# A change to a kernel

A Trainium2 kernel in Tile. Each change is traced through the code before it is run; then its result is given, and at the end why.

## The inputs

From the reference program:

~~~python
D_MODEL = 1024
BATCH = 1
SEQ = 256
DEPTH = 2
CHUNK = 64
N_MEM = 256
ROPE_THETA = 10000.0
LN_EPS = 1e-5
POOL_GROUPS = 4
POOL_GROUP_DIM = 128
POOL_WINDOWS = (2, 4, 8, 16)
POOL_WIDTH = POOL_GROUPS * POOL_GROUP_DIM
ATT_HEADS = 8
ATT_HEAD_DIM = 64
ATT_WIDTH = ATT_HEADS * ATT_HEAD_DIM
IDX_HEADS = 8
IDX_HEAD_DIM = 64
TOPK_MAX = 256
Q_BLOCK = 128
MEM_HEADS = 4
MEM_HEAD_DIM = 128
MEM_WIDTH = MEM_HEADS * MEM_HEAD_DIM
N_BRANCH = 3
BRANCH_WIDTH = 512
IN_WIDTHS = (POOL_WIDTH, ATT_WIDTH, ATT_WIDTH, ATT_WIDTH, IDX_HEADS * IDX_HEAD_DIM,
             IDX_HEAD_DIM, IDX_HEADS, MEM_WIDTH, N_BRANCH * D_MODEL)
D_IN = sum(IN_WIDTHS)
N_EXPERTS = 16
N_GROUPS = 4
EXPERTS_PER_GROUP = N_EXPERTS // N_GROUPS
TOP_K_EXPERTS = 2
GROUP_SCORE_TOPK = 2
D_EXPERT = 512
MOE_BLOCK = 128
DN_ALPHA = (2 * DEPTH) ** 0.25
DN_BETA = (8 * DEPTH) ** -0.25
kernel_name = 'hybrid_pool_dsa_mem_moe_deepnorm'
_drawn_inputs = setup_inputs
def setup_inputs(seed: int = 0) -> dict:
    key = jax.random.key(seed)
    ks = jax.random.split(key, 20)
    f32 = jnp.float32
    nrm = lambda k, shape, scale: jax.random.normal(k, shape, f32) * scale
    return {
        'x': nrm(ks[0], (BATCH, SEQ, D_MODEL), 1.0),
        'mem': nrm(ks[1], (BATCH, N_MEM, D_MODEL), 1.0),
        'positions': jnp.broadcast_to(jnp.arange(SEQ, dtype=jnp.int32)[None], (BATCH, SEQ)),
        'w_in': nrm(ks[2], (DEPTH, D_MODEL, D_IN), D_MODEL ** -0.5),
        'b_in': nrm(ks[3], (DEPTH, D_IN), 0.02),
        'pool_w': nrm(ks[4], (DEPTH, POOL_GROUPS, POOL_GROUP_DIM, POOL_GROUP_DIM), POOL_GROUP_DIM ** -0.5),
        'pool_scale': 1.0 + nrm(ks[5], (DEPTH, POOL_WIDTH), 0.02),
        'w_mem_kv': nrm(ks[6], (DEPTH, D_MODEL, 2 * MEM_WIDTH), D_MODEL ** -0.5),
        'w_br': nrm(ks[7], (DEPTH, N_BRANCH, BRANCH_WIDTH, D_MODEL), DN_BETA * BRANCH_WIDTH ** -0.5),
        'w_out': nrm(ks[8], (DEPTH, D_MODEL, D_MODEL), DN_BETA * D_MODEL ** -0.5),
        'ln1_g': 1.0 + nrm(ks[9], (DEPTH, D_MODEL), 0.02),
        'ln1_b': nrm(ks[10], (DEPTH, D_MODEL), 0.02),
        'w_router': nrm(ks[11], (D_MODEL, N_EXPERTS), D_MODEL ** -0.5),
        'router_bias': nrm(ks[12], (N_EXPERTS,), 0.01),
        'w1': nrm(ks[13], (DEPTH, N_EXPERTS, D_MODEL, D_EXPERT), D_MODEL ** -0.5),
        'w3': nrm(ks[14], (DEPTH, N_EXPERTS, D_MODEL, D_EXPERT), D_MODEL ** -0.5),
        'w2': nrm(ks[15], (DEPTH, N_EXPERTS, D_EXPERT, D_MODEL), DN_BETA * D_EXPERT ** -0.5),
        'ln2_g': 1.0 + nrm(ks[16], (DEPTH, D_MODEL), 0.02),
        'ln2_b': nrm(ks[17], (DEPTH, D_MODEL), 0.02),
    }
def setup_inputs(seed=0):
    import zlib
    import numpy as np
    out = dict(_drawn_inputs(seed))
    spreads = {}
    factors = {'b_in': 3.962, 'pool_scale': 6.046}
    for name, (base, spread) in spreads.items():
        noise = np.random.default_rng([zlib.crc32(name.encode()), seed]).standard_normal(out[name].shape)
        drawn = base * np.exp(spread * noise) if base else spread * noise
        out[name] = __import__('jax').numpy.asarray(drawn.astype(out[name].dtype))
    for name, factor in factors.items():
        out[name] = (out[name] * factor).astype(out[name].dtype)
    return out
~~~

## The kernel

This version passes the check below. Parts that the changes do not touch are left out, as marked.

~~~python
import math
from contextlib import ExitStack
import numpy as np
import concourse.bacc as _bacc
import concourse.bass as bass
import concourse.tile as tile
from concourse import mybir
from concourse.bass_utils import run_bass_kernel_spmd
F32 = mybir.dt.float32
F32R = mybir.dt.float32r
BF = mybir.dt.bfloat16
I32 = mybir.dt.int32
U32 = mybir.dt.uint32
AF = mybir.ActivationFunctionType
OP = mybir.AluOpType
AX = mybir.AxisListType
PSUM = bass.MemoryType.PSUM
D = 1024
T = 256
NL = 2
NE = 16
CAP = 64
ALPHA = float((2 * NL) ** 0.25)
EPS = 1e-5
WINDOWS = (2, 4, 8, 16)
LOOK = 2
BACK = 2.0
POLL = 2
GLIM = 2.6
VLIM = 1.0
TOL = 0.0
HOOK = None
C_ID, C_RK, C_I4, C_SGN, C_INVF, C_N = 0, 128, 192, 196, 197, 198
P_BC, P_PS, P_LN, P_RB, P_N = 0, 90, 98, 162, 178
L_WR, L_FIX, L_ONE, L_TRI, L_N = 0, 128, 192, 320, 448
B_IQ, B_Q, B_K, B_MQ, B_U, B_G, B_IKW, NB = 0, 4, 8, 12, 16, 20, 44, 45
class Clock:
    WAIT = 0.15
    SAME = {"P": 0.0, "V": 0.12, "A": 0.12, "G": 0.12}
    def __init__(self):
        self.c = {e: 0.0 for e in "PVAG"}
        self.w, self.r, self.banks, self.psum = {}, {}, {}, set()
    @staticmethod
    def _key(a):
        ap = a.ap
        lo = a.offset % ap[0][0]
        return a.tensor.name, lo, lo + sum((c - 1) * st for st, c in ap[1:]) + 1
    @staticmethod
    def _size(a):
        n = 1
        for _, c in a.ap[1:]:
            n *= c
        return n
    def when(self, a, e):
        n, lo, hi = self._key(a)
        return max([t + (self.WAIT if by != e else self.SAME[e]) for l, h, t, by in self.w.get(n, ()) if l < hi and lo < h], default=0.0)
    def now(self, e):
        return max(self.c[e], self.c["P"])
    def alloc(self, tag, bufs, t):
        b = self.banks.setdefault(tag, [None] * bufs)
        old = b[-bufs]
        n = t.tensor.name
        b.append(n)
        self.psum.add(n)
        self.w[n] = [(0, 1 << 20, self.r.get(old, 0.0), "")]
        return t
    def bank(self, tag, k):
        b = self.banks.get(tag)
        if b is None:
            return 0.0
        bufs = {"pj": 2, "at": 4, "tr": 2}[tag]
        return max(self.r.get(b[len(b) - bufs + i], 0.0) for i in range(k))
# ... lines 73 to 89 left out
    def add(self, e, outs, ins, kind):
        t = self.c[e]
        for a in ins + outs:
            t = max(t, self.when(a, e))
        t += self.cost(e, outs, ins, kind)
        self.c[e] = t
        for a in ins:
            n = a.tensor.name
            self.r[n] = max(self.r.get(n, 0.0), t)
        for a in outs:
            n, lo, hi = self._key(a)
            self.w[n] = [x for x in self.w.get(n, ()) if not (lo <= x[0] and x[1] <= hi)] + [(lo, hi, t, e)]
class Engine:
    def __init__(self, eng, key, clock):
        self.eng, self.key, self.clock = eng, key, clock
    def __getattr__(self, kind):
        f = getattr(self.eng, kind)
        def call(*args, **kw):
            aps = [a for a in args if hasattr(a, "tensor")]
            outs = [kw[k] for k in ("out", "accum_out") if k in kw]
            if "out" not in kw:
                outs.insert(0, aps.pop(0))
            ins = aps + [v for k, v in kw.items() if k not in ("out", "accum_out") and hasattr(v, "tensor")]
            self.clock.add(self.key, outs, ins, kind)
            r = f(*args, **kw)
            if HOOK is not None:
                HOOK(r, self.key, self.clock.c[self.key], outs[0].tensor.name)
            return r
        return call
def body(tc, out, xT, xtok, memT, pos, cst, par, lay, pw, vb, lnr, wi, wik, wm, wb, wo, w1, w3, w2):
# ... lines 120 to 122 left out
    V, S, G, PE = (Engine(e, k, clk) for e, k in ((nc.vector, "V"), (nc.scalar, "A"), (nc.gpsimd, "G"), (nc.tensor, "P")))
    ctx.enter_context(tc.manual_schedule())
    cp = ctx.enter_context(tc.tile_pool(name="cp", bufs=1))
    slots = ctx.enter_context(tc.tile_pool(name="slots", bufs=1))
    sm = ctx.enter_context(tc.tile_pool(name="sm", bufs=2))
    ps = ctx.enter_context(tc.tile_pool(name="ps", bufs=2, space=PSUM))
    def pj(name):
        return clk.alloc("pj", 2, ps.tile([128, 512], F32, name=name, tag="pj", bufs=2))
    def at(name):
        return clk.alloc("at", 4, ps.tile([128, 512], F32, name=name, tag="at", bufs=4))
    def tr(name):
        return clk.alloc("tr", 2, ps.tile([128, 512], F32, name=name, tag="tr", bufs=2))
    NH = 24
# ... lines 136 to 141 left out
    def take(name, shape, dt=F32):
        assert fl_, (name, sorted(held))
        h = fl_.pop(0)
        held[name] = h
        return slots.tile(shape, dt, name=name, tag=h)
    def again(slot, name, shape, dt=F32):
        return slots.tile(shape, dt, name=name, tag=held[slot])
    def pump():
        while nxt[0] < len(stream) and fl_ and len(live) < limit[0]:
            key, shape, src = stream[nxt[0]]
            t = take("ck_" + "_".join(map(str, key)), shape)
            if key == (NL - 1, "w2", NE // 2 - 1, 3):
                for n in range(2):
                    nc.sync.dma_start(t[:, 4 * n:4 * n + 4], src[:, 4 * n:4 * n + 4])
            else:
                nc.sync.dma_start(t, src)
            live[key] = t
            nxt[0] += 1
    def free(*names):
        for n in names:
            fl_.append(held.pop(n))
        pump()
    def ring(n):
        limit[0] = n
        pump()
    def get(*key):
        return live[key]
    def done(*key):
        live.pop(key)
        free("ck_" + "_".join(map(str, key)))
    def done_as(name, *key):
        live.pop(key)
        held[name] = held.pop("ck_" + "_".join(map(str, key)))
    def plan(l):
        def add(key, src, c):
            stream.append(((l,) + key, [128, src.shape[-1] // c, c], src.rearrange("p (k c) -> p k c", c=c)))
# ... lines 178 to 180 left out
        for nm in order:
# ... lines 182 to 204 left out
    C = cp.tile([128, C_N], F32, name="C")
    P = cp.tile([128, P_N], F32, name="P")
    xt = cp.tile([128, 2, D], F32, name="xt")
    ident = C[:, C_ID:C_ID + 128]
    tri = cp.tile([128, 128], BF, name="tri")
    ones = cp.tile([128, 128], BF, name="ones")
    half = cp.tile([128, 2], F32, name="half")
    gs8 = cp.tile([128, 2, 8], F32, name="gs8")
    Z = {}
    def bc1(a, n):
        return a.rearrange("p (o k) -> p o k", o=1).broadcast_to([128, n, a.shape[-1]])
    def bcl(a, n):
        return a.rearrange("p (k o) -> p k o", o=1).broadcast_to([128, a.shape[-1], n])
    def bias(l, b):
        return P[:, P_BC + l * NB + b:P_BC + l * NB + b + 1]
    def ln_col(l, w, k):
        o = P_LN + (l * 4 + w) * 8 + k
        return P[:, o:o + 1]
# ... lines 223 to 241 left out
    def chain(g):
        chains.append([g, None])
    def flag(*names):
        return False, lambda: all(n in flags for n in names)
    def rdy(*aps, bank=None, n=1, e="P"):
        return True, lambda: (all(clk.when(a, e) <= clk.now(e) + (e != "P") * TOL for a in aps)
                              and (bank is None or clk.bank(bank, n) + clk.WAIT <= clk.now(e)))
    deferred = []
    def run_deferred():
        while deferred:
            deferred.pop(0)()
    def unit(view, a, b, fn):
        queue.append((first.pop() if first else split(view, a, b), fn))
        run_deferred()
        if len(queue) > LOOK:
            step()
    def step():
        (h, lo), fn = queue.pop(0)
        fn(h, lo)
        run_chains()
    def flush():
        while queue:
            run_deferred()
            step()
        run_deferred()
    def settle(upto=None):
        while chains and upto not in flags:
            n = len(chains), clk.c["P"]
            run_chains()
            if (len(chains), clk.c["P"]) == n:
                k = [c[1] for c in chains]
                run_chains(True)
                if k == [c[1] for c in chains]:
                    assert queue
                    flush()
    def split_x(raw, nm):
        hi = take(nm + "_h", [128, 8, 256], F32R)
        lo = take(nm + "_l", [128, 8, 256], F32R)
        for q in range(4):
            qs = slice(2 * q, 2 * q + 2)
            S.copy(hi[:, qs], raw[:, qs])
            V.tensor_tensor(lo[:, qs], raw[:, qs], hi[:, qs].bitcast(F32), op=OP.subtract)
        return hi, lo
    nsplit = [0]
    nmm = [0]
    def split(view, a, b):
        t = again(f"sp{nsplit[0] % 3}", "wsp", [128, 2, 1024], F32R)
        hi = t[:, 0, 0:a * b].rearrange("p (a b) -> p a b", b=b)
        lo = t[:, 1, 0:a * b].rearrange("p (a b) -> p a b", b=b)
        S.copy(hi, view)
        nsplit[0] += 1
        fast = clk.c["G"] + 2.3 < clk.c["P"] + GLIM and clk.c["V"] > clk.c["P"] + VLIM
        (G if fast else V).tensor_tensor(lo, view, hi.bitcast(F32), op=OP.subtract)
        return hi, lo
    def mm3(p, ah, al, bh, bl, first, last):
        PE.matmul(p, ah, bh, start=first, stop=False)
        PE.matmul(p, ah, bl, start=False, stop=False)
        PE.matmul(p, al, bh, start=False, stop=last)
        nmm[0] += 1
        if not last and nmm[0] % POLL == 0:
            run_chains()
    def unit_cm(l, nm, i, c, x, evac, m=128, last=False):
        ck = get(l, nm, i)
        def fn(h, lo):
            p = pj(nm)[0:m, 0:256]
            for k in range(8):
                mm3(p, h[:, k], lo[:, k], x[0][:, k], x[1][:, k], k == 0, k == 7)
            evac(p)
        unit(ck[:, :, c * m:(c + 1) * m], 8, m, fn)
        if last:
            done(l, nm, i)
    def units_cm4(l, nm, x, evac, which=(0, 1)):
        for i in which:
            for c in range(2):
                def ev(p, b=2 * i + c):
                    evac(b, p)
                    if b == 3:
                        flags[nm] = 1
                unit_cm(l, nm, i, c, x, ev, last=c == 1)
    def units_tm(l, nm, x, evac):
        for hf in range(2):
            ck = get(l, nm, hf)
            box = []
            for u in range(2):
                def fn(h, lo, u=u, hf=hf, box=box):
                    if u == 0:
                        box.extend((at if hf else pj)(nm) for _ in range(2))
                    for i in range(2):
                        for kk in range(4):
# ... lines 331 to 338 left out
                unit(ck[:, 4 * u:4 * u + 4, :], 4, 256, fn)
            done(l, nm, hf)
    def swaps(s, t):
        for a, b in ((0, 32), (32, 0), (64, 96), (96, 64)):
            if a < 64:
                S.copy(s[a:a + 32], t[b:b + 32])
            else:
                V.tensor_copy(s[a:a + 32], t[b:b + 32])
                yield
    def rotate(t, s, nb):
        G.tensor_tensor(s, s, bc1(Z["sin"], nb), op=OP.mult)
        V.tensor_tensor(t, t, bc1(Z["cos"], nb), op=OP.mult)
        yield rdy(s, e="V")
        V.tensor_tensor(t, t, s, op=OP.add)
    def rstd_of(mv, meanwhile=None):
        ve = sm.tile([128, 2], F32, name="ve", tag="ve")
        y = sm.tile([128, 2], F32, name="yn", tag="yn")
        z = sm.tile([128, 2], F32, name="zn", tag="zn")
        V.tensor_scalar(ve, mv[:, :, 1], EPS, None, op0=OP.add)
        G.tensor_tensor(y, ve, half[:, 0:2], op=OP.pow)
        V.tensor_scalar(ve, mv[:, :, 1], EPS, -0.5, op0=OP.add, op1=OP.mult)
        if meanwhile is not None:
            meanwhile()
        V.tensor_tensor(z, y, y, op=OP.mult)
# ... lines 363 to 365 left out
    def load_gb(l, w):
        gb = take("gb", [128, 2, D])
        o = (l * 4 + w) * D
        nc.gpsimd.dma_start(gb, bass.AP(tensor=lnr.tensor, offset=lnr.offset + o, ap=[[0, 128], [D, 2], [1, D]]))
        return gb
    def row_pairs(nm, lhs, rhs, i):
        K = 128 * (i + 1)
        done_ = {}
        def box(h):
            if h % 4 == 0:
                for d in range(2):
                    done_[h + d] = at(nm).rearrange("p (a k) -> p a k", k=256)
                for hh in range(h, h + 4):
                    r = slice((hh % 2) * 64, (hh % 2) * 64 + 64)
                    PE.matmul(done_[h + hh % 2][:, (hh - h) // 2, 0:K], lhs[r, hh // 2, i * 128:(i + 1) * 128], rhs(r, hh),
                              start=True, stop=True)
            return done_[h]
        return box
    def spread(l, w, hf):
        p = tr("ln")
        for kk in range(4):
            PE.transpose(p[:, kk * 128:(kk + 1) * 128], ln_col(l, w, 4 * hf + kk).broadcast_to([128, 128]), ident)
        return p
    def warm(n):
        p = at("warm")
        for i in range(n):
            PE.matmul(p.rearrange("p (a b) -> p a b", b=128)[:, 0:2], ones, bc1(ones, 2), start=True, stop=True)
    def rope_tables(l):
        a2, a3 = Z["aux2"], Z["aux3"]
        cosT, sinT = a3[:, 0:256], a3[:, 256:512]
        Z["cos"], Z["sin"] = cosT, sinT
        posi, ang, n = a2[:, 0:256].bitcast(I32), a2[:, 256:512], a2[:, 512:768]
        (nc.gpsimd if l else nc.sync).dma_start(
            posi, bass.AP(tensor=pos.tensor, offset=pos.offset, ap=[[0, 128], [1, T]]))
        yield
# ... lines 401 to 408 left out
        for _ in range(3):
            m, e = math.frexp(rest)
            c = math.ldexp(math.floor(m * 256.0) / 256.0, e)
            terms.append(c)
            rest -= c
        terms.append(float(np.float32(rest)))
        magic = 1.5 * 2.0 ** 23
        for big in (2.0 ** 14, 1.0):
# ... lines 417 to 432 left out
    def begin_layer(l):
        if l:
            for i in range(3):
                held[f"sp{i}"] = fl_.pop(0)
        return {"mkv": take("mkv", [128, 2, 4, 256])}
    def begin_aux():
        for a in ("aux", "aux2", "aux3"):
            Z[a] = take(a, [128, 2048])
# ... lines 441 to 444 left out
    for hf in range(2):
# ... lines 446 to 452 left out
    for i in range(3):
        held[f"sp{i}"] = fl_.pop(0)
    ahead = begin_layer(0)
    begin_aux()
# ... lines 457 to 459 left out
    rc = cp.tile([128, 2], F32, name="rc")
# ... lines 461 to 469 left out
    x0 = [take("x_" + a, [128, 8, 256], F32R) for a in "hl"]
    w0 = again("sp0", "wsp", [128, 2, 8, 128], F32R)
    nsplit[0] = 1
    for hf in range(2):
        for q in range(2 * hf, 2 * hf + 2):
            qs = slice(2 * q, 2 * q + 2)
            S.copy(x0[0][:, qs], xraw[:, qs])
            V.tensor_tensor(x0[1][:, qs], xraw[:, qs], x0[0][:, qs].bitcast(F32), op=OP.subtract)
        ks = slice(4 * hf, 4 * hf + 4)
        S.copy(w0[:, 0, ks], ck[:, ks, 0:128])
        V.tensor_tensor(w0[:, 1, ks], ck[:, ks, 0:128], w0[:, 0, ks].bitcast(F32), op=OP.subtract)
    X = {"x": x0}
    free("xraw")
    first = [(w0[:, 0], w0[:, 1])]
    def load_layer(l, rope):
        chain(rope)
        if l == 0:
            yield True, lambda: clk.c["P"] > 12.0
        if l:
            yield flag("x")
            nc.gpsimd.dma_start(Z["aux2"][:, 1536:1536 + L_N], lay)
        nc.gpsimd.dma_start(Z["aux"][:, 1024:1536],
                            bass.AP(tensor=vb.tensor, offset=vb.offset + l * 512, ap=[[0, 128], [1, 512]]))
        nc.gpsimd.dma_start(Z["aux"][:, 1536:2048], pw[l])
        if l == 0:
            nc.gpsimd.dma_start(xt, xtok.rearrange("p (i d) -> p i d", d=D))
            V.tensor_copy(tri, Z["aux2"][:, 1536 + L_TRI:1536 + L_TRI + 128])
            flags["tri"] = 1
    def mk_units(l, mem, mkv, which=(0, 1)):
        units_cm4(l, "mk", mem, lambda c, p: S.copy(mkv[:, 0, c], p), which)
    for l in range(NL):
        E = ahead
        def mem_units():
            mem = E["mem"]
            mkv = E["mkv"]
            if l == 0:
                mk_units(l, mem, mkv)
            mvv = mkv[:, 1].rearrange("p (i a) t -> p i (a t)", i=2)
            units_tm(l, "mv", mem, lambda i, hf, p: S.copy(mvv[:, i, hf * 256:(hf + 1) * 256], p))
# ... lines 509 to 525 left out
        iw = sm.tile([128, 2, 8], F32, name="iw", tag="iw", bufs=1)
        bmask = [aux[:, 512 + 256 * i:768 + 256 * i] for i in range(2)]
        def c_index():
# ... lines 529 to 547 left out
            for i in range(2):
                K = 128 * (i + 1)
# ... lines 550 to 569 left out
                for r in range(8):
                    m8 = sm.tile([128, 8], F32, name="m8", tag="m8")
# ... lines 572 to 590 left out
        def c_att():
# ... lines 592 to 594 left out
            for i in range(2):
                K = 128 * (i + 1)
                nk = i + 1
                mx = sm.tile([128, 8], F32, name="mx", tag="mx")
                nm = sm.tile([128, 8], F32, name="nm", tag="nm")
                su = sm.tile([128, 8], F32, name="su", tag="su")
# ... lines 601 to 650 left out
        def c_mem():
# ... lines 652 to 660 left out
            for i in range(2):
                ts_ = slice(i * 128, (i + 1) * 128)
                mx = sm.tile([128, 4], F32, name="mmx", tag="mmx")
                nm = sm.tile([128, 4], F32, name="mnm", tag="mnm")
                su = sm.tile([128, 4], F32, name="msu", tag="msu")
# ... lines 666 to 739 left out
        wc = sm.tile([128, 32], F32, name="wc", tag="wc", bufs=1)
# ... lines 741 to 757 left out
        def ev_bias(t, b0):
            return lambda c, p: S.activation(t[:, c], p, AF.Identity, bias=bias(l, b0 + c))
        units_cm4(l, "iq", x, ev_bias(iq, B_IQ))
        def ev(p):
            S.activation(ikw, p, AF.Identity, bias=bias(l, B_IKW)[0:72])
            flags["ikw"] = 1
# ... lines 764 to 784 left out
        def gate(n, c):
            b = 3 * c + n
            return gt[b // 8][:, b % 8]
# ... lines 788 to 808 left out
                    def ev(p, n=n, c=2 * cp_ + c):
                        raw = "att" not in flags or "memo" not in flags
                        S.activation(gate(n, c), p, AF.Identity if raw else AF.Sigmoid, bias=bias(l, B_G + 8 * n + c))
                        if raw:
                            raws.append(3 * c + n)
# ... lines 814 to 816 left out
        def begin_wb():
            free("x_h", "x_l", "aux", "aux3")
            mg.append(take("mg_0", [128, 2, 4, 256], F32R))
            ring(13)
# ... lines 821 to 824 left out
            def wb_mm(h, lo, n, k0):
                p = (pj("wb") if n < 2 else tr("wb"))[:, 0:256]
                for k in range(4):
                    mm3(p, h[:, k0 + k], lo[:, k0 + k], brs[n][:, 0, k], brs[n][:, 1, k], k == 0, k == 3)
                return p
# ... lines 830 to 853 left out
                def fin():
                    h, lo = mg[c // 4][:, 0, c % 4], mg[c // 4][:, 1, c % 4]
                    S.copy(h, m)
                    V.tensor_tensor(lo, m, h.bitcast(F32), op=OP.subtract)
# ... lines 858 to 861 left out
        st = sm.tile([128, 2, 4, 6], F32, name="st", tag="st")
# ... lines 863 to 915 left out
        mv = sm.tile([128, 2, 2], F32, name="mvar", tag="mvar")
        for i in range(2):
            V.bn_aggr(mv[:, i], st[:, i])
        nm = sm.tile([128, 2], F32, name="nmean", tag="mnm")
        nb = sm.tile([128, 2], F32, name="nb", tag="msu")
        lt = sm.tile([128, 2, 16], F32, name="lt", tag="r_lt", bufs=1)
        def centred():
            V.tensor_scalar(nm, mv[:, :, 0], -1.0, None, op0=OP.mult)
            for i in range(2):
                V.scalar_tensor_tensor(lt[:, i], wc[:, 0:16], nm[:, i:i + 1], lg[i], op0=OP.mult, op1=OP.add)
# ... lines 926 to 928 left out
        def rt(shape, name, dt=F32):
            return sm.tile(shape, dt, name=name, tag="r_" + name, bufs=1)
# ... lines 931 to 933 left out
        V.tensor_tensor(nb, nm, y, op=OP.mult)
# ... lines 935 to 973 left out
        V.tensor_scalar(mb, val, float(np.float32(2.0e38)), None, op0=OP.is_equal)
        rk = tr("rk")
        PE.matmul(rk[:, 0:16], tri, mb[:, 0], start=True, stop=True)
        PE.matmul(rk[:, 16:32], ones, mb[:, 0], start=True, stop=False)
# ... lines 978 to 983 left out
        XG = [take("xg", [128, 8, 256])]
# ... lines 985 to 988 left out
        PT, PQ = {}, {}
        ppt = [sm.tile([128, 2, 256], F32R, name="Pq", tag="pq", bufs=1)]
        def slot():
            ppt.append(ppt.pop(0))
            return ppt[-1]
        def onehot(qd):
            Pq = PQ[qd] = slot()
            for i in range(2):
                V.tensor_tensor(Pq[:, i].rearrange("p (e r) -> p e r", r=64), bc1(C[:, C_RK:C_RK + 64], 4),
                                bcl(rkm[:, i, 4 * qd:4 * qd + 4], 64), op=OP.is_equal)
        def gather(qd, c0=0, c1=8):
            Pq = PQ[qd]
            if qd == 1:
                XG[0] = again("xg", "xg", [128, 8, 256])
            xg = XG[0]
            for c in range(c0, c1):
                o = (tr if c % 2 == 0 else at)("gx")[:, 0:256]
                for i in range(2):
                    for hl in range(2):
                        PE.matmul(o, nh[hl][:, i, c * 128:(c + 1) * 128], Pq[:, i],
                                  start=i == 0 and hl == 0, stop=i == 1 and hl == 1)
                if (c < 4 if qd == 0 else c % 2 == 0):
                    S.activation(xg[:, c], o, AF.Identity, bias=ln_col(l, 1, c), scale=ln_col(l, 0, c))
                else:
                    V.tensor_scalar(xg[:, c], o, ln_col(l, 0, c), ln_col(l, 1, c), op0=OP.mult, op1=OP.add)
        def gates_moe():
            tmp = rt([128, 2, 16], "tmp")
            V.tensor_tensor(tmp, mb, sco, op=OP.mult)
            ws = rt([128, 2], "ws")
            V.tensor_reduce(ws, tmp, axis=AX.X, op=OP.add)
            V.reciprocal(ws, ws)
            V.tensor_tensor(Gt, tmp, bcl(ws, 16), op=OP.mult)
            V.scalar_tensor_tensor(Go, rkv[:, 0:2], float(CAP), Gt, op0=OP.is_ge, op1=OP.mult)
            cm = rt([128, 1], "cm")
            V.tensor_reduce(cm, rkv[:, 2], axis=AX.X, op=OP.max)
            V.tensor_scalar(fl, cm[0:1], float(CAP), None, op0=OP.is_gt)
        def placement(qd):
            Pq = PQ.pop(qd)
            p = tr("gs")
            for jj in range(2):
                for i in range(2):
                    PE.matmul(p[:, jj * 16:(jj + 1) * 16], Pq[:, i, jj * 128:(jj + 1) * 128].bitcast(F32), Gt[:, i],
                              start=i == 0, stop=i == 1)
            for jj in range(2):
                j = 2 * qd + jj
                V.tensor_copy(gsl[0:64, j:j + 1], p[0:64, jj * 16 + 2 * j:jj * 16 + 2 * j + 1])
                V.tensor_copy(gsl[64:128, j:j + 1], p[64:128, jj * 16 + 2 * j + 1:jj * 16 + 2 * j + 2])
            p = tr("pt")
            for jj in range(2):
                for i in range(2):
                    PE.transpose(p[:, jj * 256 + i * 128:jj * 256 + (i + 1) * 128],
                                 Pq[:, i, jj * 128:(jj + 1) * 128].bitcast(F32), ident)
            t = slot()
            V.tensor_copy(t, p.rearrange("p (j t) -> p j t", t=256))
            PT[qd] = t
        def overflow():
            v_ = nc.values_load(fl[0:1, 0:1], min_val=0, max_val=1)
            with tc.If(v_ > 0):
                xo = again("xg", "xo", [128, 8, 256])
                for k in range(8):
                    p = tr("oxt")
                    for i in range(2):
                        PE.matmul(p[:, i * 128:(i + 1) * 128], nh[0][:, i, k * 128:(k + 1) * 128].bitcast(F32),
                                  ident, start=True, stop=False)
                        PE.matmul(p[:, i * 128:(i + 1) * 128], nh[1][:, i, k * 128:(k + 1) * 128].bitcast(F32),
                                  ident, start=False, stop=True)
                    V.tensor_scalar(xo[:, k], p[:, 0:256], ln_col(l, 0, k), ln_col(l, 1, k), op0=OP.mult, op1=OP.add)
                for e in range(NE):
                    yo = [at("yo") for _ in range(4)]
                    for f in range(4):
                        wt = again("hs", "wt", [128, 2, 8, 128])
                        fs = slice(f * 128, (f + 1) * 128)
                        j, a = e // 2, e % 2
                        for i, w in enumerate((w1, w3)):
                            nc.gpsimd.dma_start(wt[:, i].rearrange("p (q k) c -> p q k c", k=2),
                                              w[l, j].rearrange("p (q e k c) -> p q e k c", q=4, e=2, k=2)[:, :, a, :, fs])
                        ph = [tr("oh1"), tr("oh3")]
                        for w in range(2):
                            for k in range(8):
                                PE.matmul(ph[w][:, 0:256], wt[:, w, k], xo[:, k], start=k == 0, stop=k == 7)
                        w2t = again("hs", "w2t", [128, 1280])
                        ht = w2t[:, 1024:1280]
                        S.activation(ht, ph[0][:, 0:256], AF.Silu)
                        V.tensor_tensor(ht, ht, ph[1][:, 0:256], op=OP.mult)
                        o = 2048 * f + 1024 * a
                        parts = [(0, o, 1024)]
                        if j == NE // 2 - 1:
                            parts = [(0, 2048 * (f // 2) + 1024 * a + 512 * (f % 2), 512)]
                            if l + 1 < NL:
                                parts += [(256 * q, 2048 * q + 1024 * a + 256 * f, 256) for q in (2, 3)]
                            else:
                                parts += [(512, 4096 + 1024 * a + 256 * f, 256)]
                                parts += [(768 + 128 * n, 6144 + 1024 * n + 512 * a + 128 * f, 128) for n in range(2)]
                        for d, o, n in parts:
                            nc.gpsimd.dma_start(w2t[:, d:d + n], w2[l, j, :, o:o + n])
                        for i in range(2):
                            for hf in range(2):
                                PE.matmul(yo[2 * i + hf], ht[:, i * 128:(i + 1) * 128], w2t[:, hf * 512:(hf + 1) * 512],
                                          start=f == 0, stop=f == 3)
                    for i in range(2):
                        for hf in range(2):
                            xs = xt[:, i, hf * 512:(hf + 1) * 512]
                            V.scalar_tensor_tensor(xs, yo[2 * i + hf], Go[:, i, e:e + 1], xs, op0=OP.mult, op1=OP.add)
        st2 = sm.tile([128, 2, 4, 6], F32, name="st2", tag="st")
        def combine_part(j, yt, a, b, bank=tr):
            o = a if j == NE // 2 - 1 else 0
            for i in range(2):
                p = bank("cb")[:, 0:b - a]
                sel = PT[j // 2][:, j % 2, i * 128:(i + 1) * 128]
                if yt.dtype == F32:
                    PE.matmul(p, sel.bitcast(F32), yt[:, 0, a:b], start=True, stop=True)
                else:
                    for hl in range(2):
                        PE.matmul(p, sel, yt[:, hl, o:o + b - a], start=hl == 0, stop=hl == 1)
                xs = xt[:, i, a:b]
                if j == 0:
                    V.scalar_tensor_tensor(xs, xs, ALPHA, p, op0=OP.mult, op1=OP.add)
                else:
                    V.tensor_tensor(xs, xs, p, op=OP.add)
        def scaled(j, yt, p, a, b):
            S.activation(yt[:, 0, a:b], p, AF.Copy, scale=gsl[:, j:j + 1])
            if yt.dtype == F32R:
                V.scalar_tensor_tensor(yt[:, 1, a:b], p, gsl[:, j:j + 1], yt[:, 0, a:b].bitcast(F32),
                                       op0=OP.mult, op1=OP.subtract)
        def stats(a, b):
            for q in range(a // 256, b // 256):
                for i in range(2):
                    V.bn_stats(st2[:, i, q], xt[:, i, q * 256:q * 256 + 256])
        def early_mem(j):
            return j == NE // 2 - 1 and l + 1 < NL
        onehot(0)
        for i in range(2):
            V.tensor_scalar(xt[:, i, 512:], xt[:, i, 512:], mv[:, i, 0:1], y[:, i:i + 1], op0=OP.subtract, op1=OP.mult)
# ... lines 1122 to 1124 left out
        ring(NH if l + 1 == NL else NH - 3)
        prev = None
        for j in range(NE // 2):
            qd, jj = j // 2, j % 2
            if early_mem(j):
                ring(8)
                mem_hl = split_x(get(l + 1, "memraw", 0), "mem")
                done(l + 1, "memraw", 0)
            if j == NE // 2 - 2:
                if l + 1 == NL:
                    held["gb"] = held.pop("nh_h")
                else:
                    free("nh_h")
                free("nh_l")
            tail = l + 1 == NL and j == NE // 2 - 1
            hp = {}
            early = early_mem(j)
            for nm in ("w1", "w3"):
                p = at("h" + nm)
                if early and nm == "w3":
                    ahead = begin_layer(l + 1)
                    ahead["mem"] = mem_hl
                    mk_units(l + 1, mem_hl, ahead["mkv"], (0,))
                for q in range(4):
                    for kk in range(2):
                        k = 2 * q + kk
                        for a in range(2):
                            o = jj * 128 + a * 64
                            PE.matmul(p[a * 64:(a + 1) * 64], XG[0][:, k, o:o + 64], get(l, nm, j, q)[:, 2 * a + kk],
                                      start=k == 0, stop=k == 7)
                    if j == 0 and q == 3:
                        done_as("hs" if nm == "w1" else "yt", l, nm, j, q)
                        if nm == "w3":
                            yt = again("yt", "yt", [128, 4, 512], F32R)
                            ppt.extend(yt[:, i].rearrange("p (i t) -> p i t", t=256) for i in (2, 3))
                            ppt.append(ppt.pop(0))
                    else:
                        done(l, nm, j, q)
                    if early and nm == "w3" and q % 2:
                        step()
                    if j == 0 and nm == "w1" and q == 1:
                        gather(0, 4, 8)
                        gates_moe()
                hp[nm] = p
                if nm == "w1":
                    hs = again("hs", "hs", [128, 2, 512])
                    sil, hid = hs[:, 0], hs[:, 1]
                    S.activation(sil, p, AF.Silu)
                    if prev is not None:
                        combine_part(prev[0], yt, 0, 512)
                        scaled(prev[0], yt, prev[1], 0, 512)
            V.tensor_tensor(sil, sil, hp["w3"], op=OP.mult)
            if prev is None:
                placement(0)
            def affine(hf):
                g_, b_ = spread(l, 0, hf), spread(l, 1, hf)
                for i in range(2):
                    xs = xt[:, i, hf * 512:hf * 512 + 512]
                    V.tensor_tensor(xs, xs, g_, op=OP.mult)
                    V.tensor_tensor(xs, xs, b_, op=OP.add)
            def rest():
                if jj == 0 and j:
                    placement(qd)
                if j == 0:
                    affine(0)
                if prev is not None:
                    combine_part(prev[0], yt, 512, 1024, at)
                if jj == 0 and qd < 3:
                    onehot(qd + 1)
                if jj == 1 and 0 < qd < 3:
                    gather(qd + 1)
            if early:
                rest()
            if j == NE // 2 - 1:
                free("xg")
                if early:
                    begin_aux()
                    rope = rope_tables(l + 1)
                    next(rope)
                    chain(load_layer(l + 1, rope))
                    mk_units(l + 1, mem_hl, ahead["mkv"], (1,))
            p = at("ht")
            for f in range(4):
                PE.transpose(p[:, f * 128:(f + 1) * 128], sil[:, f * 128:(f + 1) * 128], ident)
            S.copy(hid, p)
            if not early:
                rest()
            hT = hid.rearrange("p (f s) -> p f s", s=128)
            if j == NE // 2 - 1:
                y7 = take("yt7", [128, 2, D], F32 if tail else F32R)
            if j == 0:
                ring(NH if l + 1 == NL else NH - 5)
            if j < NE // 2 - 1:
                yp = [pj("y"), pj("y")]
                for f in range(4):
                    for hf in range(2):
                        for a in range(2):
                            PE.matmul(yp[hf][a * 64:(a + 1) * 64], hT[:, f, a * 64:(a + 1) * 64],
                                      get(l, "w2", j, f)[:, a, hf * 512:(hf + 1) * 512], start=f == 0, stop=f == 3)
                    done(l, "w2", j, f)
                scaled(j, yt, yp[0], 0, 512)
                if j == 0:
                    affine(1)
                if j == 1:
                    overflow()
                    gather(1)
                prev = (j, yp[1])
                if "gb" in held:
                    gb = again("gb", "gb", [128, 2, D])
                    for w in range(2):
                        for hf in range(2):
                            S.copy(gb[:, w, hf * 512:hf * 512 + 512], spread(l, 2 + w, hf))
                continue
            pieces = [(0, 512), (512, 768)] + ([(768, 896), (896, 1024)] if tail else [(768, 1024)])
            for n, (lo_, hi_) in enumerate(pieces):
                p = (at if n >= 2 else pj)("y")[:, 0:hi_ - lo_]
                for f in range(4):
                    q = f // 2 if n == 0 else min(n, 2) + 1
                    for a in range(2):
                        w = get(l, "w2", j, q)
                        if n == 0:
                            w = w[:, 4 * a + 2 * (f % 2):4 * a + 2 * (f % 2) + 2].rearrange("p k c -> p (k c)")
                        elif hi_ - lo_ == 128:
                            w = w[:, 4 * (n - 2) + 2 * a + f // 2, 128 * (f % 2):128 * (f % 2) + 128]
                        else:
                            w = w[:, 4 * a + f]
                        PE.matmul(p[a * 64:(a + 1) * 64], hT[:, f, a * 64:(a + 1) * 64], w, start=f == 0, stop=f == 3)
                    if f % 2 == 1 and n == 0 or f == 3 and n and hi_ % 256 == 0:
                        done(l, "w2", j, q)
                scaled(j, y7, p, lo_, hi_)
                if n == 1:
                    combine_part(j, y7, 0, 512)
                    stats(0, 512)
                if n == 2 and tail:
                    combine_part(j, y7, 512, 768)
                    stats(512, 768)
        free("hs")
        if l + 1 == NL:
            free("yt")
        mv2 = sm.tile([128, 2, 2], F32, name="mvar2", tag="mvar")
        nb2 = sm.tile([128, 2], F32, name="nb2", tag="msu")
        last = NE // 2 - 1
        def finish_stats():
            for i in range(2):
                V.bn_aggr(mv2[:, i], st2[:, i])
            y2 = rstd_of(mv2)
            V.scalar_tensor_tensor(nb2, mv2[:, :, 0], -1.0, y2, op0=OP.mult, op1=OP.mult)
            return y2
        if l + 1 < NL:
            def next_x(l=l, y7=y7):
                for q in (2, 3):
                    yield rdy(y7[:, 1, q * 256:q * 256 + 256], bank="tr", n=2)
                    combine_part(last, y7, q * 256, q * 256 + 256)
                    stats(q * 256, q * 256 + 256)
                free("yt7", "yt")
                gb = load_gb(l, 2)
                y2 = finish_stats()
                yield rdy(y2)
# ... lines 1283 to 1287 left out
                def parts(k):
                    qs = slice(k - 1, k + 1)
                    S.copy(hi[:, qs], xr[:, qs])
                    V.tensor_tensor(lo[:, qs], xr[:, qs], hi[:, qs].bitcast(F32), op=OP.subtract)
                for k2 in range(4):
                    yield rdy(xt, bank="at")
                    p = at("xtr").rearrange("p (k t) -> p k t", t=256)
                    for kk in range(2):
                        for i in range(2):
# ... lines 1297 to 1307 left out
                for i in range(2):
                    for o, op in ((0, OP.mult), (1, OP.add)):
                        yield True, lambda t=clk.c["P"] + 9.0: clk.c["P"] >= t
                        G.tensor_tensor(xt[:, i], xt[:, i], gb[:, o], op=op)
                free("gb")
            chain(next_x())
        else:
            combine_part(last, y7, 768, 896)
            combine_part(last, y7, 896, 1024, at)
            stats(768, 1024)
            y2 = finish_stats()
            def block(i, hf):
                return xt[:, i, hf * 512:hf * 512 + 512], gb[:, 0, hf * 512:hf * 512 + 512], gb[:, 1, hf * 512:hf * 512 + 512]
            def store(i, hf):
                nc.sync.dma_start(out[0, i * 128:(i + 1) * 128, hf * 512:(hf + 1) * 512], block(i, hf)[0])
# ... lines 1323 to 1325 left out
            for i, hf, e in ((0, 0, None), (1, 0, G), (0, 1, V), (1, 1, V)):
                xs, g_, b_ = block(i, hf)
                if e is None:
                    V.scalar_tensor_tensor(xs, xs, mv2[:, i, 0:1], g_, op0=OP.subtract, op1=OP.mult)
                    V.scalar_tensor_tensor(xs, xs, y2[:, i:i + 1], b_, op0=OP.mult, op1=OP.add)
                else:
                    e.tensor_tensor(xs, xs, g_, op=OP.mult)
                    e.tensor_tensor(xs, xs, b_, op=OP.add)
            for i, hf in ((0, 0), (0, 1), (1, 0), (1, 1)):
                store(i, hf)
    ctx.close()
def constants():
    c = np.zeros((128, C_N), np.float32)
    p = np.arange(128)
    c[:, C_ID:C_ID + 128] = np.eye(128)
    c[:, C_RK:C_RK + 64] = np.arange(64) - 1024
    c[:, C_I4:C_I4 + 4] = np.arange(4)
    c[:, C_SGN] = np.where(p % 64 < 32, -1.0, 1.0)
    inv = (10000.0 ** (-np.arange(32) / 32.0)).astype(np.float32)
    c[:, C_INVF] = inv[p % 32]
    return c
def layer_constants(w_router):
    c = np.zeros((128, L_N), np.float32)
    p = np.arange(128)
    c[:, L_WR:L_WR + 128] = kmajor(w_router)
    t = np.arange(16)
    for g, w in enumerate(WINDOWS):
        c[:, L_FIX + 16 * g:L_FIX + 16 * g + 16] = (np.float32(w) / np.minimum(t + 1, w).astype(np.float32))
    c[:, L_ONE:L_ONE + 128] = 1.0
    c[:, L_TRI:L_TRI + 128] = p[:, None] < p[None, :]
    return c
def kmajor(w):
    return np.ascontiguousarray(w.reshape(-1, 128, w.shape[-1]).transpose(1, 0, 2)).reshape(128, -1)
def kernel(x, mem, positions, w_in, b_in, pool_w, pool_scale, w_mem_kv, w_br, w_out, ln1_g, ln1_b,
           w_router, router_bias, w1, w3, w2, ln2_g, ln2_b):
    A = lambda a: np.asarray(a)
    x, mem, w_in, b_in = A(x), A(mem), A(w_in), A(b_in)
    w_mem_kv, w_br, w_out, w1, w3, w2 = A(w_mem_kv), A(w_br), A(w_out), A(w1), A(w3), A(w2)
# ... lines 1364 to 1405 left out
    aps = {n: nc.dram_tensor(n, a.shape, mybir.dt.from_np(a.dtype), kind="ExternalInput").ap() for n, a in arr.items()}
    o = nc.dram_tensor("out_0_dram", (1, T, D), F32, kind="ExternalOutput").ap()
# ... lines 1408 to 1412 left out
~~~

## The check

Each version is built for the chip and then run in the instruction-level simulator with its race detector on. The run must end, and the outputs must be finite and agree with the reference within bounds. A version can fail by a data race, a semaphore race, a deadlock, NaN or inf, wrong values, a read of memory that it has not written, or a refusal by the build. The simulator fills memory that was never written with NaN and refuses most reads of bytes that still belong to an earlier tile. Tile gives a tile its slot at its first write; tiles of one tag take their slots in the order in which the code first writes them, while other ready work may be reordered; a deadlock over slots is found when the kernel is built.

## Change 1, to the kernel above

~~~diff
--- before.py
+++ after.py
@@ -381,8 +381,8 @@
                               start=True, stop=True)
             return done_[h]
         return box
-    def spread(l, w, hf):
-        p = tr("ln")
+    def spread(l, w, hf, bank):
+        p = bank("ln")
         for kk in range(4):
             PE.transpose(p[:, kk * 128:(kk + 1) * 128], ln_col(l, w, 4 * hf + kk).broadcast_to([128, 128]), ident)
         return p
@@ -1022,8 +1022,8 @@
             cm = rt([128, 1], "cm")
             V.tensor_reduce(cm, rkv[:, 2], axis=AX.X, op=OP.max)
             V.tensor_scalar(fl, cm[0:1], float(CAP), None, op0=OP.is_gt)
-        def placement(qd):
-            Pq = PQ.pop(qd)
+        def slot_gates(qd):
+            Pq = PQ[qd]
             p = tr("gs")
             for jj in range(2):
                 for i in range(2):
@@ -1033,6 +1033,8 @@
                 j = 2 * qd + jj
                 V.tensor_copy(gsl[0:64, j:j + 1], p[0:64, jj * 16 + 2 * j:jj * 16 + 2 * j + 1])
                 V.tensor_copy(gsl[64:128, j:j + 1], p[64:128, jj * 16 + 2 * j + 1:jj * 16 + 2 * j + 2])
+        def placement(qd):
+            Pq = PQ.pop(qd)
             p = tr("pt")
             for jj in range(2):
                 for i in range(2):
@@ -1152,12 +1154,8 @@
                             o = jj * 128 + a * 64
                             PE.matmul(p[a * 64:(a + 1) * 64], XG[0][:, k, o:o + 64], get(l, nm, j, q)[:, 2 * a + kk],
                                       start=k == 0, stop=k == 7)
-                    if j == 0 and q == 3:
-                        done_as("hs" if nm == "w1" else "yt", l, nm, j, q)
-                        if nm == "w3":
-                            yt = again("yt", "yt", [128, 4, 512], F32R)
-                            ppt.extend(yt[:, i].rearrange("p (i t) -> p i t", t=256) for i in (2, 3))
-                            ppt.append(ppt.pop(0))
+                    if j == 0 and nm == "w1" and q == 3:
+                        done_as("hs", l, nm, j, q)
                     else:
                         done(l, nm, j, q)
                     if early and nm == "w3" and q % 2:
@@ -1174,22 +1172,22 @@
                         combine_part(prev[0], yt, 0, 512)
                         scaled(prev[0], yt, prev[1], 0, 512)
             V.tensor_tensor(sil, sil, hp["w3"], op=OP.mult)
-            if prev is None:
-                placement(0)
-            def affine(hf):
-                g_, b_ = spread(l, 0, hf), spread(l, 1, hf)
+            if prev is not None:
+                combine_part(prev[0], yt, 512, 1024, at)
+            def affine(hf, bank=tr):
+                g_, b_ = spread(l, 0, hf, bank), spread(l, 1, hf, bank)
                 for i in range(2):
                     xs = xt[:, i, hf * 512:hf * 512 + 512]
                     V.tensor_tensor(xs, xs, g_, op=OP.mult)
                     V.tensor_tensor(xs, xs, b_, op=OP.add)
             def rest():
-                if jj == 0 and j:
-                    placement(qd)
+                if jj == 0:
+                    slot_gates(qd)
+                    if j:
+                        placement(qd)
                 if j == 0:
-                    affine(0)
-                if prev is not None:
-                    combine_part(prev[0], yt, 512, 1024, at)
-                if jj == 0 and qd < 3:
+                    affine(1, at)
+                elif jj == 0 and qd < 3:
                     onehot(qd + 1)
                 if jj == 1 and 0 < qd < 3:
                     gather(qd + 1)
@@ -1203,6 +1201,8 @@
                     next(rope)
                     chain(load_layer(l + 1, rope))
                     mk_units(l + 1, mem_hl, ahead["mkv"], (1,))
+            if j == 0:
+                affine(0)
             p = at("ht")
             for f in range(4):
                 PE.transpose(p[:, f * 128:(f + 1) * 128], sil[:, f * 128:(f + 1) * 128], ident)
@@ -1221,10 +1221,17 @@
                         for a in range(2):
                             PE.matmul(yp[hf][a * 64:(a + 1) * 64], hT[:, f, a * 64:(a + 1) * 64],
                                       get(l, "w2", j, f)[:, a, hf * 512:(hf + 1) * 512], start=f == 0, stop=f == 3)
-                    done(l, "w2", j, f)
+                    if j == 0 and f == 3:
+                        done_as("yt", l, "w2", j, f)
+                        yt = again("yt", "yt", [128, 4, 512], F32R)
+                        ppt.extend(yt[:, i].rearrange("p (i t) -> p i t", t=256) for i in (2, 3))
+                        ppt.append(ppt.pop(0))
+                    else:
+                        done(l, "w2", j, f)
                 scaled(j, yt, yp[0], 0, 512)
                 if j == 0:
-                    affine(1)
+                    placement(0)
+                    onehot(1)
                 if j == 1:
                     overflow()
                     gather(1)
@@ -1233,7 +1240,7 @@
                     gb = again("gb", "gb", [128, 2, D])
                     for w in range(2):
                         for hf in range(2):
-                            S.copy(gb[:, w, hf * 512:hf * 512 + 512], spread(l, 2 + w, hf))
+                            S.copy(gb[:, w, hf * 512:hf * 512 + 512], spread(l, 2 + w, hf, tr))
                 continue
             pieces = [(0, 512), (512, 768)] + ([(768, 896), (896, 1024)] if tail else [(768, 1024)])
             for n, (lo_, hi_) in enumerate(pieces):
~~~

### Trace

1. Hunks in order.
- H1: `spread` takes a `bank` argument, so its PSUM tile comes from `tr` (2 slots) or `at` (4 slots).
- H2/H3: `placement` is split. `slot_gates` reads `PQ[qd]` and `Gt`, uses `tr("gs")` and writes `gsl`. `placement` pops `PQ`, uses `tr("pt")`, calls `slot()` and sets `PT`.
- H4: the `yt` slot is no longer taken from chunk (w3,0,3); that chunk is freed by `done`.
- H5: `placement(0)` leaves its place after the w3 multiply. `combine_part(prev, yt, 512, 1024, at)` moves up to that place. `rest` gains `slot_gates`, `affine(1, at)` at j=0, and skips `onehot(1)` at j=0.
- H6: `affine(0)` (tr) comes before `at("ht")` at j=0.
- H7: `yt` takes the slot of chunk (w2,0,3), and `ppt` is extended there. `placement(0)` and `onehot(1)` follow `scaled(0, yt, yp[0], 0, 512)`.
- H8: the `gb` spread passes `tr`.

2. Callers of `spread`. The printed ones are `affine` (twice) and the `gb` copy, and all pass a bank. Calls inside left-out lines (next_x, 1122 to 1124, 1323 to 1325) are not printed and are not guessed at.

3. The `ppt` rotation. A is the `sm` tile, and B, C are `yt[:, 2]`, `yt[:, 3]`.
- `onehot(0)`: ppt=[A], PQ[0]=A.
- j=0, f=3: extend gives [A,B,C], and the rotation gives [B,C,A].
- `placement(0)`: reads A, `slot()` returns B, ppt=[C,A,B], PT[0]=B.
- `onehot(1)`: returns C, ppt=[A,B,C].
- j=2 `placement(1)`: returns A, PT[1]=A. `onehot(2)` returns B and overwrites PT[0].
- j=4: PT[2]=C, PQ[3]=A. j=6: PT[3]=B.

Is PT[0] overwritten before its last read? The last reads are `combine_part(1, ..., 0, 512)` after w1 of j=2 and `combine_part(1, ..., 512, 1024, at)`, now before `rest()`. Both precede `onehot(2)` in code. PT[1]=A is last read at j=4 before `rest()`, whose `onehot(3)` then takes A. PT[2]=C is read at j=6 and is not overwritten. Each overwrite follows its last reader.

Does `slot()` run at j=0 while ppt has one entry? `slot_gates` never calls it, and `elif jj == 0 and qd < 3` skips `onehot(1)` at j=0. The next call is `placement(0)`, after the extend.

4. `gsl` and `Gt`. `gates_moe()` writes `Gt` during w1 of j=0, at q=1. `slot_gates(0)` runs in `rest()` at j=0 and writes columns 0 and 1, ahead of `scaled(0, ...)`. At j=2, `PQ[1]` exists from `onehot(1)` at the end of j=0, and `gather(1)` at j=1 only reads it. `slot_gates(1)` reads `PQ[1]` before `placement(1)` pops it. Column j-1 is read by `scaled(prev[0], ...)`, which is disjoint from columns 2qd and 2qd+1.

5. Contents of `yt`. Halves 0 and 1 hold hi and lo of one 512-wide piece, and `o = 0` for j<7.
- End of j: `scaled(j, yt, yp[0], 0, 512)` writes piece one.
- j+1 after w1: `combine_part(prev, yt, 0, 512)` reads it, then `scaled(prev[0], yt, prev[1], 0, 512)` writes piece two.
- The moved `combine_part(..., 512, 1024, at)` reads piece two after that write and before the next `scaled(j+1, ...)`.

At j=7 with `early`, the call runs before `rest()`, still in that window. The first use of the name `yt` is `scaled(0, ...)`, directly after `again("yt", ...)`.

6. The `yt` slot. It takes the tag held by `ck_l_w2_0_3`. The old tile's last readers are the four f=3 matmuls, printed above `done_as`. The first write of `yt` is `scaled(0, yt, yp[0])`, which needs the `yp[0]` matmuls, and the slot release needs the `yp[1]` matmuls as well. None of these matmuls depends on `yt`, so no cycle forms.

On size, `yt` is 4×512×4 = 8192 bytes per partition. The w2 chunk is indexed `[:, a, hf*512:...]`, which is 2×1024×4 = 8192 bytes, and `take(a, [128, 2048])` uses the same slots. Nothing grows.

7. Slot count. The w3 chunk is returned earlier, so `pump` may take it under `limit`. Does a later `take` find `fl_` empty? `ring(NH - 5)` at j=0 now runs before `yt` is held. With l=0 the limit falls from 21 to 19, so pumping does not rise there, and each later `done` frees a slot. For the last layer the limit is 24 throughout, so pumping is bounded by free slots. After f=3 of j=0 one slot is held as `yt` in both versions, so the totals agree from then on. No `take` is printed between w3 and w2 of j=0. The takes at j=7 see the same holdings. Were the w2 j=0 chunks live for `get`? One more slot is free in that window than before, which helps. `plan` is left out.

8. `at` slots at j=0. The order is hw1, two `gx` (c=5,7), hw3, ht, g_, b_.
- hw3 is the fourth since hw1. Before ht, hw1's reader `S.activation(sil, p, AF.Silu)` is already written.
- The two `gx` tiles are both read in `gather`, before g_ and b_.
- At j=1, hw1 reuses the hw3 slot (read by the `sil` multiply), hw3 reuses ht's slot (read by `S.copy(hid, p)`), and the cb pair reuses g_ and b_ (read inside `affine`).

For j≥1 the order is hw1, hw3, cb, cb, ht. Then ht reuses hw1, and the cb pair reuses tiles from the previous trip. At j=7 early, `mk_units` uses `pj`. Every reused slot has its readers earlier in code.

9. `tr` slots at j=0. After `gx` (c=4,6), `affine(0)` takes both slots. `gs` then reuses g_, whose reads are VectorE instructions written earlier. `pt` reuses b_, and the j=1 cb pair reuses `gs` and `pt`, both copied out. No third tile is live beside a g_/b_ pair.

10. Values of `xt`. The printed line after `onehot(0)` normalises `xt[:, i, 512:]`. The lower half is handled in left-out lines before the loop. Both `affine` calls run in j=0, once per half, before the first `combine_part(0, ...)` at j=1 scales by `ALPHA`. `overflow()` follows both j=0 combines, as it did before the change; the second is now earlier in j=1. Its additions are therefore not scaled.

11. Engines and banks. `affine(1, at)` has one PSUM input and one SBUF input per VectorE instruction, which the Trainium skill, PSUM — Partial Sum Buffer, allows. Each spread fills its own bank with four fp32 transposes and no accumulation. At the end of j=0, ScalarE and VectorE read `yp[0]` as before. The writes to B and C are VectorE writes to SBUF ranges disjoint from halves 0 and 1, and Tile generates their semaphores. No manual wait is removed.

12. Weighing. No fault follows from the printed lines. The riskiest new access is the first write of `yt` into the slot of chunk (w2,0,3), with `placement(0)` writing B right after. It is closed by the slot release of chunk (w2,0,3), which waits for the f=3 matmuls; these stand in code before `scaled(0, ...)` and `placement(0)`. The remaining risk lies in the slot accounting and `spread` calls in left-out lines. The forecast is a pass.

Verdict before the run: it passes the check (chance of passing: 85 in 100).

### Result

The version passed the check.

## Why change 1 passed

A near version read memory that it had not written, or went out of bounds:

~~~text
RuntimeError: Attempt to read data for sbuf tensor gsl_3195 (id: 236) accessed memory that's uninitialized
~~~

From that version to this one:

~~~diff
--- before.py
+++ after.py
@@ -1023,6 +1023,6 @@
             V.tensor_reduce(cm, rkv[:, 2], axis=AX.X, op=OP.max)
             V.tensor_scalar(fl, cm[0:1], float(CAP), None, op0=OP.is_gt)
-        def placement(qd):
-            Pq = PQ.pop(qd)
+        def slot_gates(qd):
+            Pq = PQ[qd]
             p = tr("gs")
             for jj in range(2):
@@ -1034,4 +1034,6 @@
                 V.tensor_copy(gsl[0:64, j:j + 1], p[0:64, jj * 16 + 2 * j:jj * 16 + 2 * j + 1])
                 V.tensor_copy(gsl[64:128, j:j + 1], p[64:128, jj * 16 + 2 * j + 1:jj * 16 + 2 * j + 2])
+        def placement(qd):
+            Pq = PQ.pop(qd)
             p = tr("pt")
             for jj in range(2):
@@ -1180,6 +1182,8 @@
                     V.tensor_tensor(xs, xs, b_, op=OP.add)
             def rest():
-                if jj == 0 and j:
-                    placement(qd)
+                if jj == 0:
+                    slot_gates(qd)
+                    if j:
+                        placement(qd)
                 if j == 0:
                     affine(1, at)
~~~

The fragile place is the first read of `gsl`. At j=0, `scaled(j, yt, yp[0], 0, 512)` reads `scale=gsl[:, j:j + 1]`, column 0. The change puts `placement(0)` after that call, where its `slot()` takes one of the `ppt` entries that appear only once `yt` is taken at f=3 of w2. In the kernel before the change, `if prev is None: placement(0)` ran ahead of the w2 matmuls and wrote `gsl` in time.

The near version kept the `V.tensor_copy(gsl[...])` lines inside `placement`, and its `rest()` had `if jj == 0 and j:`, which skips j=0. Columns 0 and 1 were therefore written only after `scaled(0, ...)` had read column 0. The message reports an uninitialized read of `gsl_3195`. It names no instruction; the first printed reader of `gsl` is the `S.activation` in that call, and the VectorE read that follows it needs that activation's output.

This version moves the writes into `slot_gates`, which reads `PQ[qd]` without popping it and takes no `slot()`. The lines `if jj == 0: slot_gates(qd)` run it at j=0, 2, 4 and 6, each time before `scaled(j, ...)`.

The rule, for `gsl` here as for most reads, is that bytes must be written before their first read in code order. The order comes from the code, and the refusal comes from the message. No chip run is shown.

The trace in hindsight. Step 4 decided it: `slot_gates(0)` writes columns 0 and 1 before `scaled(0, ...)`. Step 12 ranked the `yt` slot riskiest; the near version broke on `gsl`.

Step 5, "The first use of the name `yt` is `scaled(0, ...)`": `ppt.extend(yt[:, i]...)` uses it first; `scaled` is the first write.

Step 8, "For j≥1 the order is hw1, hw3, cb, cb, ht": `gather` adds four `at("gx")` tiles at j=1, 3 and 5, and `overflow` adds four `yo` tiles per expert at j=1. At j=7 the pieces with `n >= 2` add `at("y")` tiles, one in the first layer and two in the last.

Steps 2 and 7 rested on left-out lines; step 10's "lower half is handled in left-out lines" was a guess. The pass settles the `spread` callers, the slot count and the `xt` values for these inputs in the simulator.

To carry over. When a call to a helper that does two jobs is moved later for the sake of one job, list every buffer the helper writes and check on the first loop trip that each is still written before its first reader.
